# A change to a kernel

A Trainium2 kernel in Tile. Each change is traced through the code before it is run; then its result is given, and at the end why.

## The inputs

From the reference program:

~~~python
D_MODEL = 1024
BATCH = 1
SEQ = 2048
DEPTH = 1
DEC_BATCH = 8
DEC_SEQ = 16
PAST_LEN = 256
CHUNK = 64
MIX_WIDTH = D_MODEL
HG_WIDTH = MIX_WIDTH // 2
HG_HEAD_DIM = 128
HG_HEADS = HG_WIDTH // HG_HEAD_DIM
ATT_WIDTH = MIX_WIDTH - HG_WIDTH
ATT_HEAD_DIM = 64
ATT_HEADS = ATT_WIDTH // ATT_HEAD_DIM
LEFT_CHUNKS = 8
ATT_REACH = LEFT_CHUNKS * CHUNK
BAND = ATT_REACH + CHUNK
REL_CLIP = 128
N_REL = 2 * REL_CLIP + 1
D_FF = 4 * D_MODEL
IN_WIDTH = 4 * HG_WIDTH + 3 * ATT_WIDTH
SPLITS = [HG_WIDTH, 2 * HG_WIDTH, 3 * HG_WIDTH, 4 * HG_WIDTH,
          4 * HG_WIDTH + ATT_WIDTH, 4 * HG_WIDTH + 2 * ATT_WIDTH]
EPS = 1e-6
NEG = -1e30
kernel_name = 'hymba_hgrn2_chunkband_stream_step'
_drawn_inputs = setup_inputs
def setup_inputs(seed: int = 0) -> dict:
    key = jax.random.key(seed)
    ks = jax.random.split(key, 16)
    n = lambda k, shape, s: (jax.random.normal(k, shape, jnp.float32) * s)
    att_cache_len = min(ATT_REACH, PAST_LEN)
    return {
        'x_prompt': n(ks[0], (BATCH, SEQ, D_MODEL), 1.0),
        'x_sample': n(ks[1], (DEC_BATCH, DEC_SEQ, D_MODEL), 1.0),
        'state_hgrn': n(ks[2], (DEPTH, DEC_BATCH, HG_HEADS, HG_HEAD_DIM, HG_HEAD_DIM), 0.5),
        'cache_k': n(ks[3], (DEPTH, DEC_BATCH, att_cache_len, ATT_HEADS, ATT_HEAD_DIM), 1.0),
        'cache_v': n(ks[4], (DEPTH, DEC_BATCH, att_cache_len, ATT_HEADS, ATT_HEAD_DIM), 1.0),
        'lb_param': n(ks[5], (DEPTH, HG_WIDTH), 0.5),
        'norm1_g': 1.0 + n(ks[6], (DEPTH, D_MODEL), 0.1),
        'w_in': n(ks[7], (DEPTH, D_MODEL, IN_WIDTH), D_MODEL ** -0.5),
        'hg_norm_g': 1.0 + n(ks[8], (DEPTH, HG_WIDTH), 0.1),
        'rel_bias': n(ks[9], (DEPTH, ATT_HEADS, N_REL), 0.5),
        'att_norm_g': 1.0 + n(ks[10], (DEPTH, ATT_WIDTH), 0.1),
        'w_out': n(ks[11], (DEPTH, MIX_WIDTH, D_MODEL), MIX_WIDTH ** -0.5),
        'norm2_g': 1.0 + n(ks[12], (DEPTH, D_MODEL), 0.1),
        'w_up': n(ks[13], (DEPTH, D_MODEL, D_FF), D_MODEL ** -0.5),
        'w_down': n(ks[14], (DEPTH, D_FF, D_MODEL), 0.5 * D_FF ** -0.5),
        'final_norm_g': 1.0 + n(ks[15], (D_MODEL,), 0.1),
    }
def setup_inputs(seed=0):
    import zlib
    import numpy as np
    out = dict(_drawn_inputs(seed))
    spreads = {}
    factors = {}
    for name, (base, spread) in spreads.items():
        noise = np.random.default_rng([zlib.crc32(name.encode()), seed]).standard_normal(out[name].shape)
        drawn = base * np.exp(spread * noise) if base else spread * noise
        out[name] = __import__('jax').numpy.asarray(drawn.astype(out[name].dtype))
    for name, factor in factors.items():
        out[name] = (out[name] * factor).astype(out[name].dtype)
    return out
~~~

## The kernel

This version passes the check below. Parts that the changes do not touch are left out, as marked.

~~~python
from contextlib import ExitStack
import concourse.bass as bass
import concourse.tile as tile
from concourse import mybir
from concourse.masks import make_identity
from concourse._compat import with_exitstack
F32 = mybir.dt.float32
F32R = mybir.dt.float32r
BF16 = mybir.dt.bfloat16
U8 = mybir.dt.uint8
AF = mybir.ActivationFunctionType
ALU = mybir.AluOpType
PSUM = bass.MemoryType.PSUM
DRAM = bass.MemoryType.DRAM
P = 128
D = 1024
KT = D // P
NPT = 16
NTT = 17
HGH = 4
AH = 8
DFF = 4096
# ... lines 23 to 30 stand in the diff
    s = n // k
    return [(i * s, s) for i in range(k)]
class Ctx:
    pass
def consts(c, pool):
    nc = c.nc
# ... lines 37 to 40 left out
def gain_tile(c, pool, name, parts):
    t = pool.tile([P, D], F32, name=name)
    o = 0
    for a in parts:
        n = a.shape[-1]
        c.nc.sync.dma_start(out=t[:, o:o + n], in_=a.broadcast_to([P, n]))
        o += n
    return t
def rsq(c, ss, n, width, key=""):
    nc = c.nc
    r = c.small.tile([P, 8], F32, tag="r" + key, name="r", bufs=4)
    nc.gpsimd.tensor_scalar(out=r[:, :n], in0=ss, scalar1=1.0 / width, scalar2=EPS,
                            op0=ALU.mult, op1=ALU.add)
    nc.gpsimd.tensor_tensor(out=r[:, :n], in0=r[:, :n], in1=c.mhalf[:, :n], op=ALU.pow)
    return r
def sumsq(c, x, n, key=""):
    nc = c.nc
    junk = c.junk.tile([P, n], BF16, tag="junk" + key, name="junk")
    ss = c.small.tile([P, 1], F32, tag="ss" + key, name="ss", bufs=4)
    nc.scalar.activation(junk[:, :n], x, AF.Square, accum_out=ss)
    return ss
def rows(c, prompt, sample, t):
    return prompt[t * P:(t + 1) * P, :] if t < NPT else sample
def transpose_split(c, src, hi, lo, col, nk=KT):
    nc = c.nc
    for k0 in range(0, nk, 4):
        ps = c.ps_tx.tile([P, 4, P], F32, tag=c.ps_tx_tag, name="tx")
        for k in range(4):
            nc.tensor.transpose(ps[:, k, :], src[:, (k0 + k) * P:(k0 + k + 1) * P], c.ident)
        h = hi[:, k0:k0 + 4, col:col + P]
        nc.scalar.copy(h, ps)
        nc.vector.tensor_tensor(out=lo[:, k0:k0 + 4, col:col + P], in0=ps, in1=h.bitcast(F32),
                                op=ALU.subtract)
def norm_rows(c, x, g, out, key=""):
    r = rsq(c, sumsq(c, x, D, key), 1, D, key)
# ... lines 76 to 115 stand in the diff
    c.wraw = s.enter_context(c.tc.tile_pool(name="wraw", bufs=raws))
    c.wsp = s.enter_context(c.tc.tile_pool(name="wsp", bufs=bufs))
class W:
    def __init__(self, c, w, r0, c0, ncol=WC, nk=KT):
        nc = c.nc
        self.p = []
        pw = c.piece
        self.kp = kp = pw // ncol
        for k0 in range(0, nk, kp):
            raw = c.wraw.tile([P, pw], F32, tag="wraw", name="wraw")
            nc.sync.dma_start(
                out=raw.rearrange("p (k c) -> p k c", k=kp),
                in_=w[r0 + k0 * P:r0 + (k0 + kp) * P, c0:c0 + ncol].rearrange("(k p) c -> p k c", p=P))
            hi = c.wsp.tile([P, pw], F32R, tag="whi", name="whi")
            lo = c.wsp.tile([P, pw], F32R, tag="wlo", name="wlo")
            nc.scalar.copy(hi, raw)
            eng = nc.gpsimd if c.wcount % 3 == 2 else nc.vector
            c.wcount += 1
            eng.tensor_tensor(out=lo, in0=raw, in1=hi.bitcast(F32), op=ALU.subtract)
            self.p.append(tuple(x.rearrange("p (k c) -> p k c", k=kp) for x in (hi, lo)))
    def hi(self, k, s):
        return self.p[k // self.kp][0][:, k % self.kp, s]
    def lo(self, k, s):
        return self.p[k // self.kp][1][:, k % self.kp, s]
def mm3(c, ps, pairs):
    nc = c.nc
    n = len(pairs)
    for i, (lh, ll, rh, rl) in enumerate(pairs):
        nc.tensor.matmul(ps, lh, rh, start=(i == 0), stop=False)
# ... lines 145 to 151 stand in the diff
            ps = c.ps_mm.tile([P, 512], F32, tag="mm", name="mm")[:, :cn]
# ... lines 153 to 162 stand in the diff
        yield j, ps
def fm_cost(cs):
    return 0.01 * (cs.stop - cs.start)
def lower_bound(c, pool):
    nc = c.nc
    a = pool.tile([P, 4], F32, name="lb_a")
    e = pool.tile([P, 4], F32, name="lb_e")
    c.lb = pool.tile([P, 4], F32, name="lb")
    c.lb1 = pool.tile([P, 4], F32, name="lb1")
    nc.sync.dma_start(out=a, in_=c.lb_param.rearrange("o (h p) -> p (o h)", p=P))
    mx = pool.tile([P, 4], F32, name="lb_m")
    nc.vector.tensor_copy(mx, a)
    nc.vector.tensor_tensor(out=a, in0=a, in1=mx, op=ALU.subtract)
    nc.scalar.activation(e, a, AF.Exp)
    nc.vector.reciprocal(a, e)
# ... lines 178 to 218 stand in the diff
    ts = slice(j * P, (j + 1) * P)
    q, f, v, gate = g.q[:, :, ts], g.f[:, :, ts], g.v[j], g.gate[j]
    top = 16 if sample else P
    qp = c.hw.tile([P, HGH, P], F32, tag="qp", name="qp")
    ks = c.hw.tile([P, HGH, P], F32, tag="ks", name="ks")
    tp = c.hw.tile([P, HGH * P], F32, tag="tp", name="tp")
    sc = c.hw.tile([P, HGH, P], F32, tag="sc", name="sc")
    nc.vector.tensor_tensor(out=qp, in0=q, in1=f, op=ALU.mult)
    nc.scalar.activation(ks, f, AF.Copy, bias=1.0, scale=-1.0)
    ps = c.ps_sc.tile([P, HGH, P], F32, tag=f"sc{t % 2}", name="ps_sc")
    for h in range(HGH):
        nc.tensor.matmul(ps[:, h, :], ks[:, h, :], q[:, h, :], start=True, stop=True)
    nc.vector.tensor_tensor(out=sc, in0=ps, in1=c.ident[:, None, :].broadcast_to([P, HGH, P]), op=ALU.mult)
    tcur, B, off, lev = f, 1, 0, 0
    while B < top:
        n2 = P // (2 * B)
        ps = c.ps_sc.tile([P, HGH, P], F32, tag=f"sc{t % 2}", name="ps_sc")
        if B >= 32:
            for n in range(n2):
                s0, t0 = 2 * B * n, 2 * B * n + B
                for h in range(HGH):
                    nc.tensor.matmul(ps[s0:s0 + B, h, t0:t0 + B], ks[:, h, s0:s0 + B],
                                     qp[:, h, t0:t0 + B], start=True, stop=True)
                nc.scalar.copy(sc[s0:s0 + B, :, t0:t0 + B], ps[s0:s0 + B, :, t0:t0 + B])
        else:
            for h in range(HGH):
                nc.tensor.matmul(ps[:, h, :], ks[:, h, :], qp[:, h, :], start=True, stop=True)
            nc.vector.copy_predicated(sc, c.lmask[:, lev, None, :].broadcast_to([P, HGH, P]), ps)
        tv = tcur.rearrange("p h (n two) -> p h n two", two=2)
        if B == 1:
            qv = qp.rearrange("p h (n two) -> p h n two", two=2)[:, :, :, 1]
            kv = ks.rearrange("p h (n two) -> p h n two", two=2)[:, :, :, 0]
            nc.vector.tensor_tensor(out=qv, in0=qv, in1=tv[:, :, :, 0], op=ALU.mult)
# ... lines 252 to 264 left out
    ps = c.ps_st.tile([P, HGH, P], F32, tag="st", name="ps_kt")
# ... lines 266 to 289 left out
    else:
        for h in range(HGH):
            nc.tensor.matmul(po[:, h, :], sc[:, h, :], vv[:, h, :], start=True, stop=False)
            for b0 in range(0, 8, 4):
# ... lines 294 to 299 left out
                nc.vector.tensor_tensor(out=vm, in0=vv[:, h, None, :].broadcast_to([P, 4, P]),
                                        in1=c.brow[:, b0:b0 + 4, None].broadcast_to([P, 4, P]), op=ALU.mult)
# ... lines 302 to 304 left out
                pst = c.ps_st.tile([P, HGH, P], F32, tag="st", name="ps_st")
                nc.tensor.matmul(pst, kt[:, h, :], vm, start=True, stop=True)
                for b in range(4):
                    nc.vector.scalar_tensor_tensor(out=s0[:, b, :], in0=s0[:, b, :],
                                                   scalar=tcur[:, h, b0 + b:b0 + b + 1], in1=pst[:, b, :],
                                                   op0=ALU.mult, op1=ALU.add)
                nc.sync.dma_start(out=c.o_ss[b0:b0 + 4, h].rearrange("b k v -> k b v"), in_=s0)
                yield 0.375
    ss = c.small.tile([P, 4], F32, tag="ss4", name="ss4", bufs=4)
    junk = c.junk.tile([P, P], BF16, tag="junkh", name="junk")
    for h in range(HGH):
        nc.scalar.activation(junk, po[:, h, :], AF.Square, accum_out=ss[:, h:h + 1])
    r = rsq(c, ss, 4, 128, "h")
    ob = c.ob.tile([P, 512], F32, tag="ob", name="ob")
    for h in range(HGH):
        hs = slice(h * P, (h + 1) * P)
        nc.vector.scalar_tensor_tensor(out=ob[:, hs], in0=po[:, h, :], scalar=r[:, h:h + 1], in1=gate[:, hs],
                                       op0=ALU.mult, op1=ALU.mult)
    nc.gpsimd.dma_start(out=c.og[t * P:(t + 1) * P, 0:512], in_=ob)
    yield 2.0
def phase_hgrn(c):
    tc, nc = c.tc, c.nc
    with ExitStack() as s:
# ... lines 328 to 335 stand in the diff
        c.hw = pool("h_work", 2)
        c.ob = pool("h_ob", 1)
        c.smp = pool("h_smp", 1)
        c.ps_mm = pool("h_psmm", 2, space=PSUM)
        c.ps_tx, c.ps_tx_tag = pool("h_pstr", 2, space=PSUM), "tx"
        c.ps_sc = pool("h_pssc", 1, space=PSUM)
        c.ps_o = pool("h_pso", 1, space=PSUM)
        c.ps_st = pool("h_psst", 1, space=PSUM)
        lower_bound(c, cp)
        c.lmask = cp.tile([P, 5, P], U8, name="lmask")
        mf = c.xin.tile([P, D], F32, tag="x", name="mf")[:, :5 * P]
        nc.sync.dma_start(out=mf.rearrange("p (l t) -> p l t", l=5), in_=c.m_lev.rearrange("l s t -> s l t"))
        nc.vector.tensor_copy(c.lmask.rearrange("p l t -> p (l t)"), mf)
        c.brow = cp.tile([P, 8], F32, name="brow")
        nc.sync.dma_start(out=c.brow, in_=c.m_row)
        c.qm = [cp.tile([P, 4 * 144], F32, name=f"qm{i}") for i in range(2)]
# ... lines 352 to 369 stand in the diff
    nc.sync.dma_start(out=c.bias, in_=c.bias_p)
    nc.vector.tensor_scalar(out=c.bias, in0=c.bias, scalar1=-1.0, scalar2=None, op0=ALU.mult)
    nc.vector.memset(c.bias[0:64, :, 576:640], BIG)
    nc.vector.memset(c.bias[64:128, :, 0:64], BIG)
def att_finish(c, o, t):
    nc = c.nc
    r = rsq(c, sumsq(c, o, 512, "a"), 1, 512, "a")
    nc.vector.tensor_scalar(out=o, in0=o, scalar1=r[:, 0:1], scalar2=None, op0=ALU.mult)
    nc.gpsimd.dma_start(out=c.og[t * P:(t + 1) * P, 512:1024], in_=o)
def att_group(c, g, tiles):
    nc = c.nc
    tiles = [t for t in tiles if t < NPT]
# ... lines 382 to 388 stand in the diff
            k0 = 512 + j * P + P - Wn
            b0 = 640 - Wn
            halves = [(0, 0, Wn)] if Wn <= 512 else [(0, 0, 320), (1, 320, 320)]
            qc = slice(j * P, (j + 1) * P)
            pts = []
            for e in range(2):
                h = 2 * ft + e
                es = slice(64 * e, 64 * e + 64)
# ... lines 397 to 406 stand in the diff
                    Sv, bv, sv = S[:, :, :320], c.bias[:, h, :].rearrange("p (a b) -> p a b", a=2), \
                        s.rearrange("p (a b) -> p a b", a=2)
                else:
                    Sv, bv, sv = S[:, 0, :Wn], c.bias[:, h, b0:], s[:, :Wn]
                nc.vector.tensor_tensor_reduce(out=sv, in0=Sv, in1=bv, scale=1.0, scalar=3e38,
                                               op0=ALU.add, op1=ALU.min, accum_out=m)
                nc.scalar.activation(s[:, :Wn], s[:, :Wn], AF.Exp, bias=m, scale=-1.0,
                                     accum_out=rs[j][:, h:h + 1])
                pt = c.pt.tile([P, 5, P], F32, tag="pt", name="pt")
                for a in range(0, nk, 3):
                    n = min(3, nk - a)
                    ps = c.ps_tr.tile([P, 4, P], F32, tag="tr", name="tr")
                    for x in range(n):
                        nc.tensor.transpose(ps[:, x, :], s[:, (a + x) * P:(a + x + 1) * P], c.ident)
                    (nc.scalar.copy if a else nc.vector.tensor_copy)(pt[:, a:a + n, :], ps[:, :n, :])
                pts.append(pt)
            for x in range(nk):
                for e in range(2):
                    h = 2 * ft + e
                    nc.tensor.matmul(poT[64 * e:64 * e + 64, j, :], g.vt[i - nk + 1 + x][:, 64 * h:64 * h + 64],
                                     pts[e][:, x, :], start=(x == 0), stop=(x == nk - 1))
            if j == len(tiles) - 1:
                nc.scalar.copy(oT[:, :j + 1, ft, :], poT[:, :j + 1, :])
                g.done = ft + 1
            yield 3.5
    for j, i in enumerate(tiles):
        ps = c.ps_po.tile([P, 4, P], F32, tag="po", name="tr")
        for ft in range(4):
            nc.tensor.transpose(ps[:, ft, :], oT[:, j, ft, :], c.ident)
        rr = c.small.tile([P, AH], F32, tag="rr", name="rr", bufs=3)
        nc.vector.reciprocal(rr, rs[j])
        o = c.ob.tile([P, 512], F32, tag="oa", name="oa")
# ... lines 439 to 443 left out
def att_sample(c, qbd, kraw, vs):
# ... lines 445 to 448 left out
    oT = c.ob.tile([P, 4, P], F32, tag="oT", name="oT", bufs=1)
    for b in range(8):
        kc = c.smp.tile([P, 2, 512], F32, tag="kc", name="kc", bufs=2)
# ... lines 452 to 461 left out
        S = c.ps_s.tile([P, 512], F32, tag="S", name="S")
        for ft in range(4):
# ... lines 464 to 475 left out
        nc.vector.tensor_scalar(out=pz.rearrange("p a b -> p (a b)")[:, 0:256], in0=s[:, 0:256],
                                scalar1=rr, scalar2=None, op0=ALU.mult)
        nc.vector.tensor_scalar(out=pz[:, 2, 16 * b:16 * b + 16], in0=s[:, 256:272],
                                scalar1=rr, scalar2=None, op0=ALU.mult)
        ps = c.ps_tr.tile([P, 4, P], F32, tag="tr", name="tr")
        for x in range(3):
            nc.tensor.transpose(ps[:, x, :], pz[:, x, :], c.ident)
        pt = c.pt.tile([P, 5, P], F32, tag="pt", name="pt")
        nc.scalar.copy(pt[:, :3, :], ps[:, :3, :])
        po = c.ps_po.tile([P, 4, P], F32, tag="po", name="ps_os")[:, :, :32]
        for ft in range(4):
            for x in range(3):
                vv = vs if x == 2 else vc[:, x, :]
                nc.tensor.matmul(po[:, ft, :], vv[:, ft * P:(ft + 1) * P], pt[:, x, 32 * ft:32 * ft + 32],
                                 start=(x == 0), stop=(x == 2))
        for e in range(2):
            nc.vector.tensor_copy(oT[64 * e:64 * e + 64, :, 16 * b:16 * b + 16],
                                  po[64 * e:64 * e + 64, :, 16 * e:16 * e + 16])
        yield 1.0
    ps = c.ps_po.tile([P, 4, P], F32, tag="po", name="tr")
    for ft in range(4):
        nc.tensor.transpose(ps[:, ft, :], oT[:, ft, :], c.ident)
    o = c.ob.tile([P, 512], F32, tag="oa", name="oa")
    nc.scalar.copy(o, ps.rearrange("p a b -> p (a b)"))
    att_finish(c, o, NPT)
def k_rows_out(c, raw, tiles, ft):
    nc = c.nc
    js = [j for j, t in enumerate(tiles) if t >= NPT - 4]
    ps = c.ps_mm.tile([P, 4, P], F32, tag="mm", name="tr")
    for j in js:
        nc.tensor.transpose(ps[:, j, :], raw[:, j * P:(j + 1) * P], c.ident)
    kb = c.ob.tile([P, 4, P], F32, tag="ob", name="kb", bufs=1)
    nc.scalar.copy(kb[:, js[0]:js[-1] + 1, :], ps[:, js[0]:js[-1] + 1, :])
    for j in js:
# ... lines 510 to 610 stand in the diff
        c.sp = pool("a_s", 3)
        c.ps_mm = pool("a_psmm", 1, space=PSUM)
        c.ps_po = pool("a_pspo", 1, space=PSUM)
        c.ps_tx, c.ps_tx_tag = c.ps_mm, "mm"
        c.ps_tr = pool("a_pstr", 2, space=PSUM)
        c.ps_s = pool("a_pss", 2, space=PSUM)
        qbd = c.keep.tile([P, 4, 8, 32], F32, name="qbd")
# ... lines 618 to 634 stand in the diff
        def pool(name, bufs, **k):
            return s.enter_context(tc.tile_pool(name=name, bufs=bufs, **k))
        cp = pool("o_const", 1)
        wpools(c, s, 8)
        oTp = pool("o_oT", 2)
        yp = pool("o_y", 3)
        c.ob = pool("o_ob", 2)
        c.smp = pool("o_smp", 2)
        c.pt = pool("o_pt", 2)
        c.sp = pool("o_s", 2)
        c.ps_mm = pool("o_psmm", 2, space=PSUM)
        c.ps_tr = pool("o_pstr", 2, space=PSUM)
        c.ps_s = pool("o_pss", 1, space=PSUM)
        c.ps_po = pool("o_pspo", 1, space=PSUM)
        c.ps_tx, c.ps_tx_tag = pool("o_pstx", 2, space=PSUM), "tx"
        gc = gain_tile(c, cp, "gc", [c.hg_g, c.att_g])
        ws = [W(c, c.w_out, 0, ch * WC) for ch in range(D // WC)]
        def out_tiles():
            for t in range(NTT):
                if t == NPT:
                    while not done:
                        yield None
# ... lines 657 to 669 stand in the diff
                yield 1.0
        def sample():
            yield from att_sample(c, *c.sam)
            done.append(1)
        done = []
        weave(out_tiles(), 15.0, sample(), 8.0)
def phase_mlp(c):
    tc, nc = c.tc, c.nc
    GMAX = max(len(g) for g in GROUPS_M) * P
    FC = WC
    with ExitStack() as s:
        def pool(name, bufs, **k):
            return s.enter_context(tc.tile_pool(name=name, bufs=bufs, **k))
        cp = pool("m_const", 1)
        wpools(c, s, 4)
        hp = pool("m_h", 2)
# ... lines 686 to 688 left out
        c.ps_mm = pool("m_psmm", 6, space=PSUM)
        c.ps_tx, c.ps_tx_tag = pool("m_pstx", 2, space=PSUM), "tx"
        g2 = gain_tile(c, cp, "g2", [c.norm2_g])
        gf = gain_tile(c, cp, "gf", [c.final_g])
        def prepare(tiles, g):
            g.hi = hp.tile([P, KT, GMAX], F32R, tag="h_hi", name="h_hi")
            g.lo = hp.tile([P, KT, GMAX], F32R, tag="h_lo", name="h_lo")
            for j, t in enumerate(tiles):
                x2 = c.xin.tile([P, D], F32, tag="x", name="x2")
                nc.sync.dma_start(out=x2, in_=c.x1[t * P:(t + 1) * P, :])
                norm_rows(c, x2, g2, x2)
                transpose_split(c, x2, g.hi, g.lo, j * P)
                yield 1.0
        def mlp(tiles, g):
            n = len(tiles) * P
            ys = []
            for t in tiles:
                y = yp.tile([P, D], F32, tag="y", name="y")
                nc.sync.dma_start(out=y, in_=c.x1[t * P:(t + 1) * P, :])
                ys.append(y)
            for fc in range(DFF // FC):
# ... lines 710 to 716 stand in the diff
                    nc.vector.scalar_tensor_tensor(out=u2, in0=ps, scalar=0.0, in1=u2,
                                                   op0=ALU.max, op1=ALU.mult)
                    nc.scalar.copy(uh[:, f, cs], u2)
                    nc.vector.tensor_tensor(out=ul[:, f, cs], in0=u2, in1=uh.bitcast(F32)[:, f, cs],
                                            op=ALU.subtract)
                wd = [W(c, c.w_down, fc * FC, d0, ncol=512, nk=FC // P) for d0 in range(0, D, 512)]
                full = slice(0, 512)
                for j, y in enumerate(ys):
                    ts = slice(j * P, (j + 1) * P)
                    for dc, w in enumerate(wd):
                        ps = c.ps_mm.tile([P, 512], F32, tag="mm", name="mm")
                        mm3(c, ps, [(uh[:, k, ts], ul[:, k, ts], w.hi(k, full), w.lo(k, full))
                                    for k in range(FC // P)])
                        ysl = y[:, dc * 512:(dc + 1) * 512]
                        nc.vector.tensor_tensor(out=ysl, in0=ps, in1=ysl, op=ALU.add)
                yield 1.0
            for t, y in zip(tiles, ys):
                norm_rows(c, y, gf, y, "y")
                nc.gpsimd.dma_start(out=rows(c, c.y_p, c.y_s, t), in_=y)
        g = Ctx()
        run(prepare(GROUPS_M[0], g))
        for tiles, nxt in zip(GROUPS_M, GROUPS_M[1:] + [None]):
            if nxt is None:
                run(mlp(tiles, g))
            else:
                gn = Ctx()
                weave(mlp(tiles, g), 17.0, prepare(nxt, gn), len(nxt))
                g = gn
@with_exitstack
def hymba_kernel(ctx, tc, x_prompt, x_sample, state_hgrn, cache_k, cache_v, lb_param, norm1_g, w_in,
                 hg_norm_g, bias_p, bias_s, att_norm_g, w_out, norm2_g, w_up, w_down, final_norm_g,
                 m_lev, m_row,
                 y_p, y_s, o_sp, o_kp, o_vp, o_ss, o_ks, o_vs, phases=7, dbg=None):
    c = Ctx()
    c.tc, c.nc = tc, tc.nc
    c.x_prompt, c.x_sample, c.state_in = x_prompt, x_sample, state_hgrn
    c.cache_k, c.cache_v, c.lb_param, c.w_in = cache_k, cache_v, lb_param, w_in
    c.hg_g, c.bias_p, c.bias_s, c.att_g, c.w_out = hg_norm_g, bias_p, bias_s, att_norm_g, w_out
    c.norm2_g, c.w_up, c.w_down, c.final_g = norm2_g, w_up, w_down, final_norm_g
    c.m_lev, c.m_row = m_lev, m_row
    c.y_p, c.y_s, c.o_sp, c.o_kp, c.o_vp, c.o_ss, c.o_ks, c.o_vs = y_p, y_s, o_sp, o_kp, o_vp, o_ss, o_ks, o_vs
    c.wcount = 0
    def pool(name, bufs, **k):
# ... lines 760 to 777 stand in the diff
_OUTS = [(2048, 1024), (128, 1024), (4, 128, 128), (512, 512), (512, 512),
         (8, 4, 128, 128), (128, 512), (128, 512)]
def _layout(inp):
    import numpy as np
    f = lambda a, *s: np.ascontiguousarray(np.asarray(a)).reshape(*s)
# ... lines 783 to 790 left out
    return [
        ("x_prompt", f(inp["x_prompt"], 2048, 1024)),
        ("x_sample", f(inp["x_sample"], 128, 1024)),
# ... lines 794 to 797 left out
        ("norm1_g", f(inp["norm1_g"], 1, 1024)),
        ("w_in", f(inp["w_in"], 1024, 3584)),
# ... lines 800 to 811 left out
def kernel(**inputs):
# ... lines 813 to 825 left out
    y_p, y_s, sp, kp, vp, ss, ks, vs = (r[f"out_{i}"] for i in range(len(_OUTS)))
# ... lines 827 to 829 left out
~~~

## The check

Each version is built for the chip and then run in the instruction-level simulator with its race detector on. The run must end, and the outputs must be finite and agree with the reference within bounds. A version can fail by a data race, a semaphore race, a deadlock, NaN or inf, wrong values, a read of memory that it has not written, or a refusal by the build. The simulator fills memory that was never written with NaN and refuses most reads of bytes that still belong to an earlier tile. Tile gives a tile its slot at its first write; tiles of one tag take their slots in the order in which the code first writes them, while other ready work may be reordered; a deadlock over slots is found when the kernel is built.

## Change 1, to the kernel above

~~~diff
--- before.py
+++ after.py
@@ -23,8 +23,7 @@
 EPS = 1e-6
 BIG = 1e30
 WC = 256
-GROUPS_H = [[0, 1, 2, 16], [3, 4, 5, 6], [7, 8, 9, 10], [11, 12, 13], [14, 15]]
-GROUPS_A = [[0, 1, 16], [2, 3, 4], [5, 6, 7], [8, 9, 10], [11, 12, 13], [14, 15]]
+GROUPS = [[0, 1, 16], [2, 3, 4], [5, 6, 7], [8, 9, 10], [11, 12, 13], [14, 15]]
 GROUPS_M = [list(range(0, 6)), list(range(6, 12)), list(range(12, 17))]
 def splits(n):
     k = -(-n // 512)
@@ -76,40 +75,40 @@
     c.nc.vector.scalar_tensor_tensor(out=out, in0=x, scalar=r[:, 0:1], in1=g,
                                      op0=ALU.mult, op1=ALU.mult)
 def weave(a, na, b, nb):
-    da = db = 0.0
-    live_a = live_b = True
-    stuck = False
-    while live_a or live_b:
-        if live_a and not stuck and (not live_b or da * nb <= db * na):
-            try:
-                w = next(a)
-                if w is None:
-                    stuck = True
-                else:
-                    da += w
-            except StopIteration:
-                live_a = False
-        else:
-            stuck = False
-            try:
-                db += next(b)
-            except StopIteration:
-                live_b = False
+    done = [0.0, 0.0]
+    live = [True, True]
+    turn = None
+    while any(live):
+        i = turn if turn is not None else int(done[0] * nb > done[1] * na)
+        turn = None
+        if not live[i]:
+            i = 1 - i
+        try:
+            w = next((a, b)[i])
+            if w is None:
+                turn = 1 - i
+            else:
+                done[i] += w
+        except StopIteration:
+            live[i] = False
 def run(gen):
     for _ in gen:
         pass
-def build_hT(c, pool, tiles, out):
-    nc = c.nc
-    n = len(tiles) * P
-    hi = pool.tile([P, KT, n], F32R, tag="hT_hi", name="hT_hi")
-    lo = pool.tile([P, KT, n], F32R, tag="hT_lo", name="hT_lo")
-    out.extend((hi, lo))
-    for j, t in enumerate(tiles):
+class HT:
+    def __init__(self, c, tiles):
+        n = len(tiles) * P
+        self.c, self.tiles, self.next = c, tiles, 0
+        self.hi = c.hTp.tile([P, KT, n], F32R, tag="hT_hi", name="hT_hi")
+        self.lo = c.hTp.tile([P, KT, n], F32R, tag="hT_lo", name="hT_lo")
+    def add(self):
+        c, j = self.c, self.next
+        if j == len(self.tiles):
+            return
+        self.next += 1
         x = c.xin.tile([P, D], F32, tag="x", name="x")
-        nc.sync.dma_start(out=x, in_=rows(c, c.x_prompt, c.x_sample, t))
+        c.nc.sync.dma_start(out=x, in_=rows(c, c.x_prompt, c.x_sample, self.tiles[j]))
         norm_rows(c, x, c.g1, x)
-        transpose_split(c, x, hi, lo, j * P)
-        yield 1.0
+        transpose_split(c, x, self.hi, self.lo, j * P)
 def wpools(c, s, bufs, piece=1024, raws=2):
     c.piece = piece
     c.junk = s.enter_context(c.tc.tile_pool(name="junk", bufs=1))
@@ -145,7 +144,7 @@
         nc.tensor.matmul(ps, lh, rl, start=False, stop=False)
         nc.tensor.matmul(ps, ll, rh, start=False, stop=(i == n - 1))
 def proj_fm(c, w, hT, n):
-    hi, lo = hT
+    hi, lo = hT.hi, hT.lo
     for f in range(WC // P):
         fs = slice(f * P, (f + 1) * P)
         for c0, cn in splits(n):
@@ -153,10 +152,10 @@
             cs = slice(c0, c0 + cn)
             mm3(c, ps, [(w.hi(k, fs), w.lo(k, fs), hi[:, k, cs], lo[:, k, cs]) for k in range(KT)])
             yield f, cs, ps
-def proj_tm(c, w, hT, ntile):
-    hi, lo = hT
+def proj_tm(c, w, hT, js):
+    hi, lo = hT.hi, hT.lo
     full = slice(0, WC)
-    for j in range(ntile):
+    for j in js:
         ts = slice(j * P, (j + 1) * P)
         ps = c.ps_mm.tile([P, 512], F32, tag="mm", name="mm")[:, :WC]
         mm3(c, ps, [(hi[:, k, ts], lo[:, k, ts], w.hi(k, full), w.lo(k, full)) for k in range(KT)])
@@ -178,41 +177,61 @@
     nc.vector.tensor_tensor(out=e, in0=e, in1=a, op=ALU.mult)
     nc.vector.tensor_tensor(out=c.lb, in0=e, in1=e, op=ALU.subtract)
     nc.vector.tensor_scalar(out=c.lb1, in0=c.lb, scalar1=-1.0, scalar2=1.0, op0=ALU.mult, op1=ALU.add)
-def hgrn_proj(c, tiles, g):
-    nc = c.nc
-    n = len(tiles) * P
-    hT = []
-    yield from build_hT(c, c.hTp, tiles, hT)
-    g.q = c.hp.tile([P, HGH, n], F32, tag="q", name="q")
-    g.f = c.hp.tile([P, HGH, n], F32, tag="f", name="f")
-    g.v = [c.hv.tile([P, 512], F32, tag="v", name="v") for _ in tiles]
-    g.gate = [c.hv.tile([P, 512], F32, tag="gate", name="gate") for _ in tiles]
-    for ch in range(2):
-        w = W(c, c.w_in, 0, 1024 + ch * WC)
-        for j, ps in proj_tm(c, w, hT, len(tiles)):
-            nc.scalar.copy(g.v[j][:, ch * WC:(ch + 1) * WC], ps)
-            yield 2.6
-    for ch in range(2):
-        w = W(c, c.w_in, 0, 1536 + ch * WC)
-        for j, ps in proj_tm(c, w, hT, len(tiles)):
-            sg = c.sig.tile([P, 512], F32, tag="sig", name="sig")[:, :WC]
-            nc.scalar.activation(sg, ps, AF.Sigmoid)
-            nc.vector.tensor_tensor(out=g.gate[j][:, ch * WC:(ch + 1) * WC], in0=ps, in1=sg, op=ALU.mult)
-            yield 2.6
-    for ch in range(2):
-        w = W(c, c.w_in, 0, 512 + ch * WC)
-        for f, cs, ps in proj_fm(c, w, hT, n):
-            h = ch * 2 + f
-            sg = c.sig.tile([P, 512], F32, tag="sig", name="sig")[:, :cs.stop - cs.start]
-            nc.scalar.activation(sg, ps, AF.Sigmoid)
-            nc.vector.tensor_scalar(out=g.f[:, h, cs], in0=sg, scalar1=c.lb1[:, h:h + 1],
-                                    scalar2=c.lb[:, h:h + 1], op0=ALU.mult, op1=ALU.add)
-            yield fm_cost(cs)
-    for ch in range(2):
-        w = W(c, c.w_in, 0, ch * WC)
-        for f, cs, ps in proj_fm(c, w, hT, n):
-            nc.scalar.copy(g.q[:, ch * 2 + f, cs], ps)
-            yield fm_cost(cs)
+def hgrn_proj(c, gs):
+    nc = c.nc
+    hT = HT(c, GROUPS[0])
+    for gi, g in enumerate(gs):
+        tiles = GROUPS[gi]
+        n = len(tiles) * P
+        nxt = None
+        g.v = [c.hv.tile([P, 512], F32, tag="v", name="v") for _ in tiles]
+        def tok(w, dst, ch, sig, pre=None, post=None):
+            for j in range(len(tiles)):
+                if pre:
+                    pre()
+                for _, ps in proj_tm(c, w, hT, [j]):
+                    d = dst[j][:, ch * WC:(ch + 1) * WC]
+                    if sig:
+                        sg = c.sig.tile([P, 512], F32, tag="sig", name="sig")[:, :WC]
+                        nc.scalar.activation(sg, ps, AF.Sigmoid)
+                        nc.vector.tensor_tensor(out=d, in0=ps, in1=sg, op=ALU.mult)
+                    else:
+                        nc.scalar.copy(d, ps)
+                    yield 2.6
+        w = W(c, c.w_in, 0, 1024)
+        yield from tok(w, g.v, 0, False, pre=hT.add)
+        g.q = c.hp.tile([P, HGH, n], F32, tag="q", name="q")
+        g.f = c.hp.tile([P, HGH, n], F32, tag="f", name="f")
+        for ch in range(2):
+            w = W(c, c.w_in, 0, 512 + ch * WC)
+            for f, cs, ps in proj_fm(c, w, hT, n):
+                h = ch * 2 + f
+                sg = c.sig.tile([P, 512], F32, tag="sig", name="sig")[:, :cs.stop - cs.start]
+                nc.scalar.activation(sg, ps, AF.Sigmoid)
+                nc.vector.tensor_scalar(out=g.f[:, h, cs], in0=sg, scalar1=c.lb1[:, h:h + 1],
+                                        scalar2=c.lb[:, h:h + 1], op0=ALU.mult, op1=ALU.add)
+                yield fm_cost(cs)
+        for ch in range(2):
+            w = W(c, c.w_in, 0, ch * WC)
+            for f, cs, ps in proj_fm(c, w, hT, n):
+                nc.scalar.copy(g.q[:, ch * 2 + f, cs], ps)
+                yield fm_cost(cs)
+        w = W(c, c.w_in, 0, 1024 + WC)
+        yield from tok(w, g.v, 1, False)
+        g.gate = [c.hv.tile([P, 512], F32, tag="gate", name="gate") for _ in tiles]
+        for ch in range(2):
+            w = W(c, c.w_in, 0, 1536 + ch * WC)
+            if ch and gi + 1 < len(gs):
+                nxt = HT(c, GROUPS[gi + 1])
+            k = 0
+            for cost in tok(w, g.gate, ch, True):
+                if nxt and k:
+                    nxt.add()
+                    cost += 1.0
+                k += 1
+                yield cost
+        g.ready = True
+        hT = nxt
 def hgrn_tile(c, g, j, t):
     nc = c.nc
     sample = t == NPT
@@ -328,8 +347,6 @@
         def pool(name, bufs, **k):
             return s.enter_context(tc.tile_pool(name=name, bufs=bufs, **k))
         cp = pool("h_const", 1)
-        wpools(c, s, 4)
-        c.hTp = pool("h_hT", 1)
         c.hp = pool("h_proj", 2)
         c.hv = pool("h_v", 8)
         c.sig = pool("h_sig", 2)
@@ -352,18 +369,16 @@
         for x in c.qm:
             nc.gpsimd.memset(x, 0.0)
         c.state = cp.tile([P, HGH, P], F32, name="state")
-        def scan(g, tiles):
-            for j, t in enumerate(tiles):
-                yield from hgrn_tile(c, g, j, t)
-        g = Ctx()
-        run(hgrn_proj(c, GROUPS_H[0], g))
-        for tiles, nxt in zip(GROUPS_H, GROUPS_H[1:] + [None]):
-            if nxt is None:
-                run(scan(g, tiles))
-            else:
-                g2 = Ctx()
-                weave(hgrn_proj(c, nxt, g2), 21.7 * len(nxt), scan(g, tiles), 9.0 * len(tiles))
-                g = g2
+        gs = [Ctx() for _ in GROUPS]
+        for g in gs:
+            g.ready = False
+        def scan():
+            for g, tiles in zip(gs, GROUPS):
+                while not g.ready:
+                    yield None
+                for j, t in enumerate(tiles):
+                    yield from hgrn_tile(c, g, j, t)
+        weave(hgrn_proj(c, gs), 21.7, scan(), 9.0)
 def att_bias(c, pool):
     nc = c.nc
     c.bias = pool.tile([P, AH, 640], F32, name="bias")
@@ -382,7 +397,10 @@
     oT = c.ob.tile([P, 3, 4, P], F32, tag="oT", name="oT", bufs=1)
     rs = [c.small.tile([P, AH], F32, tag=f"rsum{j}", name="rs") for j in range(len(tiles))]
     for ft in range(4):
+        while g.nk <= ft or (ft >= 2 and not g.nv):
+            yield None
         poT = c.ps_po.tile([P, 4, P], F32, tag="po", name="ps_oT")
+        q, ql = g.q[ft]
         for j, i in enumerate(tiles):
             nk = min(i, 4) + 1
             Wn = nk * P
@@ -397,10 +415,8 @@
                 S = c.ps_s.tile([P, 2, 512], F32, tag="S", name="S")
                 for (bk, o, n) in halves:
                     kc = slice(k0 + o, k0 + o + n)
-                    nc.tensor.matmul(S[:, bk, :n], g.qs[ft][:, e, qc], c.KH[ft][:, e, kc],
-                                     start=True, stop=False)
-                    nc.tensor.matmul(S[:, bk, :n], g.qs[ft][es, e, qc], c.KL[ft][es, kc],
-                                     start=False, stop=True)
+                    nc.tensor.matmul(S[:, bk, :n], q[:, e, qc], c.K[ft][:, e, kc], start=True, stop=False)
+                    nc.tensor.matmul(S[:, bk, :n], ql[es, qc], c.K[ft][es, e, kc], start=False, stop=True)
                 s = c.sp.tile([P, 640], F32, tag="s", name="s")
                 m = c.small.tile([P, 1], F32, tag="m", name="m", bufs=4)
                 if len(halves) == 2:
@@ -510,101 +526,99 @@
         t = tiles[j]
         dst = c.o_kp[(t - 12) * P:(t - 11) * P, :] if t < NPT else c.o_ks
         nc.sync.dma_start(out=dst[:, ft * P:(ft + 1) * P], in_=kb[:, j, :])
+def att_proj(c, gs):
+    nc = c.nc
+    GMAX = max(len(x) for x in GROUPS) * P
+    qbd, ksam, vsam = c.sam
+    hT = HT(c, GROUPS[0])
+    vt = {}
+    for gi, g in enumerate(gs):
+        tiles = GROUPS[gi]
+        prv = gs[gi - 1] if gi else None
+        n = len(tiles) * P
+        npr = len([t for t in tiles if t < NPT]) * P
+        past = min(512, tiles[0] * P)
+        shift = prv.npr if prv else 0
+        sample = NPT in tiles
+        kout = any(t >= NPT - 4 for t in tiles)
+        nxt = None
+        g.npr, g.vt = npr, vt
+        for t in tiles:
+            vt[t] = c.vp.tile([P, 512], F32, tag="vt", name="vt") if t < NPT else vsam
+        w = W(c, c.w_in, 0, 3072)
+        for j, t in enumerate(tiles):
+            hT.add()
+            for _, ps in proj_tm(c, w, hT, [j]):
+                nc.scalar.copy(vt[t][:, 0:WC], ps)
+                yield 2.6
+        for ch in range(2):
+            w = W(c, c.w_in, 0, 2048 + ch * WC)
+            for f, cs, ps in proj_fm(c, w, hT, n):
+                ft = ch * 2 + f
+                q = c.qp_.tile([P, 2, GMAX], F32R, tag="qd", name="qd")
+                ql = c.qp_.tile([P, GMAX], F32R, tag="ql", name="ql")
+                g.q[ft] = (q, ql)
+                for e in range(2):
+                    src = slice(64 * e, 64 * e + 64)
+                    oth = slice(64 - 64 * e, 128 - 64 * e)
+                    nc.scalar.activation(q[src, e, :npr], ps[src, :npr], AF.Copy, scale=-0.125)
+                    nc.vector.scalar_tensor_tensor(
+                        out=ql[src, :npr], in0=ps[src, :npr], scalar=-0.125,
+                        in1=q.bitcast(F32)[src, e, :npr], op0=ALU.mult, op1=ALU.subtract)
+                    nc.scalar.activation(q[oth, e, :npr], ps[src, :npr], AF.Copy, scale=-0.125)
+                    if sample:
+                        nc.scalar.activation(
+                            qbd[src, ft, :, 16 * e:16 * e + 16],
+                            ps[src, npr:npr + P].rearrange("p (b t) -> p b t", b=8), AF.Copy, scale=-0.125)
+                yield fm_cost(cs)
+        for ch in range(2):
+            w = W(c, c.w_in, 0, 2560 + ch * WC)
+            for f, cs, ps in proj_fm(c, w, hT, n):
+                ft = ch * 2 + f
+                while prv and prv.done <= ft:
+                    yield None
+                K = c.K[ft]
+                if shift:
+                    for o in range(512 - past, 512, shift):
+                        m = min(shift, 512 - o)
+                        nc.vector.tensor_copy(K[:, :, o:o + m], K.bitcast(F32)[:, :, o + shift:o + shift + m])
+                kc = slice(512, 512 + npr)
+                for e in range(2):
+                    src = slice(64 * e, 64 * e + 64)
+                    oth = slice(64 - 64 * e, 128 - 64 * e)
+                    nc.scalar.copy(K[src, e, kc], ps[src, :npr])
+                    nc.vector.tensor_tensor(out=K[oth, e, kc], in0=ps[src, :npr],
+                                            in1=K.bitcast(F32)[src, e, kc], op=ALU.subtract)
+                if kout:
+                    raw = c.krp.tile([P, GMAX], F32, tag="kraw", name="kraw")
+                    nc.scalar.copy(raw[:, :n], ps)
+                    k_rows_out(c, raw, tiles, ft)
+                    if sample:
+                        nc.gpsimd.tensor_copy(ksam[:, ft, :], raw[:, npr:npr + P])
+                g.nk = ft + 1
+                yield fm_cost(cs)
+        w = W(c, c.w_in, 0, 3072 + WC)
+        if gi + 1 < len(gs):
+            nxt = HT(c, GROUPS[gi + 1])
+        for j, t in enumerate(tiles):
+            for _, ps in proj_tm(c, w, hT, [j]):
+                nc.scalar.copy(vt[t][:, WC:2 * WC], ps)
+            if t >= NPT - 4:
+                nc.sync.dma_start(out=c.o_vp[(t - 12) * P:(t - 11) * P, :] if t < NPT else c.o_vs, in_=vt[t])
+            if nxt and j:
+                nxt.add()
+            yield 3.6
+        g.nv = True
+        hT = nxt
 def phase_att(c):
     tc, nc = c.tc, c.nc
-    with ExitStack() as s:
-        c.ob = s.enter_context(tc.tile_pool(name="a_ob", bufs=2))
-        c.pt = s.enter_context(tc.tile_pool(name="a_pt", bufs=3))
-        c.sp = s.enter_context(tc.tile_pool(name="a_s", bufs=3))
-        c.ps_mm = s.enter_context(tc.tile_pool(name="a_psmm", bufs=1, space=PSUM))
-        c.ps_po = s.enter_context(tc.tile_pool(name="a_pspo", bufs=1, space=PSUM))
-        c.ps_tx, c.ps_tx_tag = c.ps_mm, "mm"
-        c.ps_tr = s.enter_context(tc.tile_pool(name="a_pstr", bufs=2, space=PSUM))
-        c.ps_s = s.enter_context(tc.tile_pool(name="a_pss", bufs=2, space=PSUM))
-        qbd = c.keep.tile([P, 4, 8, 32], F32, name="qbd")
-        ksam = c.keep.tile([P, 4, P], F32, name="ksam")
-        vsam = c.keep.tile([P, 512], F32, name="vsam")
-        att_prompt(c, qbd, ksam, vsam)
-        c.sam = (qbd, ksam, vsam)
-def att_proj(c, tiles, g, prv):
-    nc = c.nc
-    GMAX = max(len(x) for x in GROUPS_A) * P
-    n = len(tiles) * P
-    npr = len([t for t in tiles if t < NPT]) * P
-    past = min(512, tiles[0] * P)
-    shift = prv.npr if prv else 0
-    sample = NPT in tiles
-    kout = any(t >= NPT - 4 for t in tiles)
-    qbd, ksam, vsam = c.sam
-    g.npr, g.qs, g.done = npr, [None] * 4, 0
-    g.vt = dict(prv.vt) if prv else {}
-    hT = []
-    yield from build_hT(c, c.hTp, tiles, hT)
-    for t in tiles:
-        g.vt[t] = c.vp.tile([P, 512], F32, tag="vt", name="vt") if t < NPT else vsam
-    for ch in range(2):
-        w = W(c, c.w_in, 0, 3072 + ch * WC)
-        for j, ps in proj_tm(c, w, hT, len(tiles)):
-            nc.scalar.copy(g.vt[tiles[j]][:, ch * WC:(ch + 1) * WC], ps)
-            yield 2.6
-    for t in tiles:
-        if t >= NPT - 4:
-            nc.sync.dma_start(out=c.o_vp[(t - 12) * P:(t - 11) * P, :] if t < NPT else c.o_vs, in_=g.vt[t])
-    for ch in range(2):
-        w = W(c, c.w_in, 0, 2048 + ch * WC)
-        for f, cs, ps in proj_fm(c, w, hT, n):
-            ft = ch * 2 + f
-            g.qs[ft] = q = c.qp_.tile([P, 2, GMAX], F32R, tag="qs", name="qs")
-            for e in range(2):
-                src = slice(64 * e, 64 * e + 64)
-                oth = slice(64 - 64 * e, 128 - 64 * e)
-                nc.scalar.activation(q[src, e, :npr], ps[src, :npr], AF.Copy, scale=-0.125)
-                nc.vector.scalar_tensor_tensor(
-                    out=q[oth, e, :npr], in0=ps[src, :npr], scalar=-0.125,
-                    in1=q.bitcast(F32)[src, e, :npr], op0=ALU.mult, op1=ALU.subtract)
-                if sample:
-                    nc.scalar.activation(
-                        qbd[src, ft, :, 16 * e:16 * e + 16],
-                        ps[src, npr:npr + P].rearrange("p (b t) -> p b t", b=8), AF.Copy, scale=-0.125)
-            yield fm_cost(cs)
-    for ch in range(2):
-        w = W(c, c.w_in, 0, 2560 + ch * WC)
-        for f, cs, ps in proj_fm(c, w, hT, n):
-            ft = ch * 2 + f
-            while prv and prv.done <= ft:
-                yield None
-            KH, KL = c.KH[ft], c.KL[ft]
-            if shift:
-                for o in range(512 - past, 512, shift):
-                    m = min(shift, 512 - o)
-                    nc.vector.tensor_copy(KH[:, :, o:o + m], KH.bitcast(F32)[:, :, o + shift:o + shift + m])
-                    nc.vector.tensor_copy(KL[:, o:o + m], KL.bitcast(F32)[:, o + shift:o + shift + m])
-            kc = slice(512, 512 + npr)
-            for e in range(2):
-                src = slice(64 * e, 64 * e + 64)
-                oth = slice(64 - 64 * e, 128 - 64 * e)
-                nc.scalar.copy(KH[src, e, kc], ps[src, :npr])
-                nc.scalar.copy(KH[oth, e, kc], ps[src, :npr])
-                nc.vector.tensor_tensor(out=KL[src, kc], in0=ps[src, :npr],
-                                        in1=KH.bitcast(F32)[src, e, kc], op=ALU.subtract)
-            if kout:
-                raw = c.krp.tile([P, GMAX], F32, tag="kraw", name="kraw")
-                nc.scalar.copy(raw[:, :n], ps)
-                k_rows_out(c, raw, tiles, ft)
-                if sample:
-                    nc.gpsimd.tensor_copy(ksam[:, ft, :], raw[:, npr:npr + P])
-            yield fm_cost(cs)
-def phase_att(c):
-    tc, nc = c.tc, c.nc
-    GMAX = max(len(x) for x in GROUPS_A) * P
+    GMAX = max(len(x) for x in GROUPS) * P
     with ExitStack() as s:
         def pool(name, bufs, **k):
             return s.enter_context(tc.tile_pool(name=name, bufs=bufs, **k))
         cp = pool("a_const", 1)
-        wpools(c, s, 7, 512, 3)
-        c.hTp = pool("a_hT", 1)
-        c.qp_ = pool("a_q", 6)
-        c.vp = pool("a_v", 8)
+        c.qp_ = pool("a_q", 5)
+        c.vp = pool("a_v", 10)
         c.krp = pool("a_kr", 1)
         c.ob = pool("a_ob", 2)
         c.pt = pool("a_pt", 3)
@@ -618,17 +632,14 @@
         c.sam = (qbd, c.keep.tile([P, 4, P], F32, name="ksam"), c.keep.tile([P, 512], F32, name="vsam"))
         nc.gpsimd.memset(qbd, 0.0)
         att_bias(c, cp)
-        c.KH = [cp.tile([P, 2, 512 + GMAX], F32R, name=f"KH{i}") for i in range(4)]
-        c.KL = [cp.tile([P, 512 + GMAX], F32R, name=f"KL{i}") for i in range(4)]
-        g = Ctx()
-        run(att_proj(c, GROUPS_A[0], g, None))
-        for tiles, nxt in zip(GROUPS_A, GROUPS_A[1:] + [None]):
-            if nxt is None:
-                run(att_group(c, g, tiles))
-            else:
-                g2 = Ctx()
-                weave(att_proj(c, nxt, g2, g), 17.0 * len(nxt), att_group(c, g, tiles), 14.5 * len(tiles))
-                g = g2
+        c.K = [cp.tile([P, 2, 512 + GMAX], F32R, name=f"K{i}") for i in range(4)]
+        gs = [Ctx() for _ in GROUPS]
+        for g in gs:
+            g.nk, g.nv, g.done, g.q = 0, False, 0, [None] * 4
+        def att():
+            for g, tiles in zip(gs, GROUPS):
+                yield from att_group(c, g, tiles)
+        weave(att_proj(c, gs), 17.0, att(), 14.5)
 def phase_out(c):
     tc, nc = c.tc, c.nc
     with ExitStack() as s:
@@ -657,13 +668,14 @@
                 og = c.xin.tile([P, D], F32, tag="x", name="og")
                 nc.sync.dma_start(out=og, in_=c.og[t * P:(t + 1) * P, :])
                 nc.gpsimd.tensor_tensor(out=og, in0=og, in1=gc, op=ALU.mult)
-                ohi = oTp.tile([P, KT, P], F32R, tag="ohi", name="ohi")
-                olo = oTp.tile([P, KT, P], F32R, tag="olo", name="olo")
-                transpose_split(c, og, ohi, olo, 0)
+                oT = Ctx()
+                oT.hi = oTp.tile([P, KT, P], F32R, tag="ohi", name="ohi")
+                oT.lo = oTp.tile([P, KT, P], F32R, tag="olo", name="olo")
+                transpose_split(c, og, oT.hi, oT.lo, 0)
                 y = yp.tile([P, D], F32, tag="y", name="y")
                 nc.sync.dma_start(out=y, in_=rows(c, c.x_prompt, c.x_sample, t))
                 for ch, w in enumerate(ws):
-                    for _, ps in proj_tm(c, w, (ohi, olo), 1):
+                    for _, ps in proj_tm(c, w, oT, [0]):
                         ys = y[:, ch * WC:(ch + 1) * WC]
                         nc.vector.tensor_tensor(out=ys, in0=ps, in1=ys, op=ALU.add)
                 nc.gpsimd.dma_start(out=c.x1[t * P:(t + 1) * P, :], in_=y)
@@ -710,7 +722,7 @@
                 wu = W(c, c.w_up, 0, fc * FC)
                 uh = up.tile([P, FC // P, GMAX], F32R, tag="uh", name="uh")
                 ul = up.tile([P, FC // P, GMAX], F32R, tag="ul", name="ul")
-                for f, cs, ps in proj_fm(c, wu, (g.hi, g.lo), n):
+                for f, cs, ps in proj_fm(c, wu, g, n):
                     cn = cs.stop - cs.start
                     u2 = wp.tile([P, 384], F32, tag="u2", name="u2")[:, :cn]
                     nc.scalar.activation(u2, ps, AF.Relu)
@@ -760,18 +772,21 @@
         return ctx.enter_context(tc.tile_pool(name=name, bufs=bufs, **k))
     const = pool("const", 1)
     dram = pool("dram", 1, space=DRAM)
-    c.xin = pool("xin", 2)
+    c.xin = pool("xin", 3)
     c.small = pool("small", 2)
     consts(c, const)
     c.og = dram.tile([NTT * P, D], F32, name="og") if dbg is None else dbg
-    if phases & 3:
-        c.g1 = gain_tile(c, const, "g1", [norm1_g])
-    if phases & 1:
-        phase_hgrn(c)
     c.x1 = dram.tile([NTT * P, D], F32, name="x1")
     with tc.tile_pool(name="keep", bufs=1) as c.keep:
+        with ExitStack() as s:
+            c.g1 = gain_tile(c, s.enter_context(tc.tile_pool(name="g1p", bufs=1)), "g1", [norm1_g])
+            wpools(c, s, 7, 512, 3)
+            c.hTp = s.enter_context(tc.tile_pool(name="hT", bufs=1))
+            if phases & 1:
+                phase_hgrn(c)
+            if phases & 2:
+                phase_att(c)
         if phases & 2:
-            phase_att(c)
             phase_out(c)
     if phases & 4:
         phase_mlp(c)
~~~

### Trace

1. Hunks in order.
 - `GROUPS` replaces `GROUPS_H`/`GROUPS_A`; the largest group is now 3 tiles, 384 columns.
 - `weave` is rewritten with a `turn` variable. Class `HT` replaces `build_hT`: tags `hT_hi`/`hT_lo`, and one row tile per `add()`.
 - `proj_fm`/`proj_tm` take an object with `.hi/.lo`, and `proj_tm` takes a list `js`.
 - `hgrn_proj` covers all groups in one generator and starts the next group's `HT` during the second gate pass.
 - `phase_hgrn` loses its own `wpools` and `hTp`. One `scan()` waits on `g.ready`.
 - `att_group` waits on `g.nk`/`g.nv` and reads `(q, ql)` and `c.K`.
 - `att_proj` is rewritten: `qd`, `ql`, merged `K`, `vt` in two halves, next `HT` during the last v pass. Pools `a_q` 5, `a_v` 10.
 - `phase_out` and `phase_mlp` pass objects.
 - The top level has `xin` 3, `g1p`, shared `wpools(c, s, 7, 512, 3)`, and pool `hT` with bufs=1 across both phases.

2. `weave`. The old code gave `b` one turn after a None from `a`; now either side may yield None. Can both yield None for ever? hgrn: proj never yields None, so scan's None hands over and proj moves. Attention: proj waits for `prv.done > ft`; att waits for `g.nk > ft` or `g.nv`. Before proj reaches group gi's K pass, group gi-1 has already set nk=4 and nv=True, so att on gi-1 can run. When proj has ended, every flag is set. No endless Python loop.

3. Score arithmetic. K writes: `K[src, e]` holds the high part; `K[oth, e]` holds `ps[src] - K[src, e]`, the low part. q holds the high part on both halves, and `ql[src]` its remainder. First matmul over 128 partitions: qh·kh + qh·kl. Second over `es`: ql·kh. These are the same three products as before. Row starts are 0 and 64, the same for lhsT and rhs (`ql[es]`, `K[ft][es, e]`). Both PSUM and SBUF inputs of the subtract start on `src`, and it has only one PSUM input. Closed.

4. K shift. Group 1: shift = prv.npr = 256, past = 256, so o=256, m=256: columns 512..767 move to 256..511. Group 2: past=512, shift=384: o=0, m=384 copies 384..767; o=384, m=128 copies 768..895. Those sources hold group 1's 384 columns. Right, and gated by `prv.done`.

5. Space. hgrn: weights 40 KiB become 6+28=34; hT 32 becomes 24; q/f 32 becomes 24; xin +4. `keep` adds at most 8. It shrinks. Attention, bytes: q +4608, vt +4096, xin +4096, `junkh` +256, KL −14336: net −1280. In out and mlp g1 gives back 4096 and xin takes 4096. Closed.

6. hgrn ordering. Group 0 of scan starts once ready, then runs until 9·done[0] ≤ 21.7·done[1], so scan lags about one group. `hp` has 2 bufs per tag, so q of group 2 needs scan of group 0 ended, which is emitted by then. `v` and `gate` with 8 slots hold two groups of 3. This holds.

7. `hT` slot in hgrn. `for cost in tok(...)`: k=0 after j=0, k=1 after j=1, where `nxt.add()` runs, before the j=2 matmuls are emitted. Pool `hT` has bufs=1, so the new `hT_hi`'s first write, `nc.scalar.copy(h, ps)` in `transpose_split`, cannot take its slot until the old `hT_hi` is released, after j=2's matmuls. Do those depend on the blocked copy? Here `c.ps_tx` is its own pool with 2 slots, both filled by the two `tx` tiles of one add. The j=2 product needs only an `mm` slot from a different pool of 2, and its earlier users drain through sigmoid and multiply. `sig` has 2 slots, freed the same way. The matmuls are ready work and may be placed ahead, the old hT frees, and the copy goes on. No cycle here.

8. The same question in attention. The pools: `c.ps_mm = pool("a_psmm", 1, space=PSUM)` and `c.ps_tx, c.ps_tx_tag = c.ps_mm, "mm"`. Transposes and projections share one slot of one tag. (po 1 + tr 2 + S 2×2 banks + mm 1 = 8 banks, so the count really is one.)
 Group 0, `tiles = [0, 1, 16]`, last pass with `w = W(c, c.w_in, 0, 3072 + WC)` and `nxt = HT(c, GROUPS[1])`:
 - j=0: mm tile, copy to vt, no add.
 - j=1: mm tile, copy, then `if nxt and j: nxt.add()`. That writes a `tx` tile of tag `mm`, with 4 transposes into the only slot. Its readers are `nc.scalar.copy(h, ps)`, writing the new `hT_hi`, and the subtract, writing the new `hT_lo`.
 - The second `tx` tile (k0=4) also comes before j=2.
 - j=2: `proj_tm(c, w, hT, [2])` needs tag `mm` again and reads the old hi and lo.

9. Follow the waits. The new `hT_hi` needs the old one released (one slot); that release waits for j=2's matmuls, its last readers. Those matmuls write an `mm` tile that comes after both `tx` tiles in the code's write order. The first `tx` tile keeps the slot until the copy into new `hT_hi` has run. So copy → old hT release → j=2 matmuls → `mm` slot → copy. Could the scheduler place j=2's tile first? Tiles of one tag are first written in code order, so it could not. Could the copy take a slot elsewhere? `hTp` is `tile_pool(name="hT", bufs=1)`, same tag. The cycle is closed, with no timing in it.

10. Did the old code avoid this? `build_hT` ran at the start of the next group, after every projection of the former, so all old readers were already in front of the new `tx` tiles. The move of `add()` before the last reader is what closes the loop.

11. Remaining places. `vt` with 10 slots: tile 10 takes tile 0's slot, last read by attention tile 4 in group 1, which `prv.done` puts ahead. `qd` with 5: ft1 of the next group waits for ft0's reads in `att_group`, which use only `po`, `S` and `tr` PSUM tiles; no `mm`. `oT.hi/.lo` in `phase_out` and `g.hi/.lo` in mlp exist under those names. `hT.add()` after the last tile returns at once.

12. Weighing. Arithmetic, space and the hgrn phase hold. The attention phase meets a slot cycle between the single `mm` PSUM slot and the single `hT_hi` slot at group 0, j=1, certain on every schedule. The scheduler is expected to find no placeable instruction while building, so the forecast is a deadlock.

Verdict before the run: it deadlocks (chance of passing: 4 in 100).

### Result

The version deadlocked.

~~~text
DeadlockException: Deadlock detected!
Tile x_8828 (needed by I-8829, InstDMACopy from kernel.py::109) is waiting for a slot of tag 'x' (without tag= or offset=, a tile's tag is its name) of pool 'xin' (bufs=3); all of that tag's slots are held by x_7811, x_7861, x_7911.
Tile whi_7907 (needed by I-7909, InstTensorCopy from kernel.py::130) is waiting for a slot of tag 'whi' (without tag= or offset=, a tile's tag is its name) of pool 'wsp' (bufs=7); all of that tag's slots are held by whi_7735, whi_7741, whi_7747, whi_7753, whi_7889, whi_7895, whi_7901.
Tile wraw_8170 (needed by I-8171, InstDMACopy from kernel.py::125) is waiting for a slot of tag 'wraw' (without tag= or offset=, a tile's tag is its name) of pool 'wraw' (bufs=3); all of that tag's slots are held by wraw_7905, wraw_8158, wraw_8164.
Tile tx_7827 (needed by I-7828, InstMatmult from kernel.py::68) is waiting for a slot of tag 'mm' of pool 'a_psmm' (bufs=1); all of that tag's slots are held by tx_7820.
Tile hT_hi_7757 (needed by I-7825, InstTensorCopy from kernel.py::70) is waiting for a slot of tag 'hT_hi' (without tag= or offset=, a tile's tag is its name) of pool 'hT' (bufs=1); all of that tag's slots are held by hT_hi_7063.
If the tiles on a line above must be live at the same time, raise bufs= for their tag or give some of them another tag.
  line 838, in kernel: with tile.TileContext(nc) as tc:
~~~

## Trying a fix

Steps 8 and 9 found it: tx_7820 is the first `tx` tile of the early `nxt.add()`, holding the only `mm` slot; hT_hi_7757 is the next group's tile, waiting on hT_hi_7063. The x, whi and wraw lines follow from that. The add must follow the last product.

~~~diff
--- before.py
+++ after.py
@@ -606,5 +606,5 @@
             if t >= NPT - 4:
                 nc.sync.dma_start(out=c.o_vp[(t - 12) * P:(t - 11) * P, :] if t < NPT else c.o_vs, in_=vt[t])
-            if nxt and j:
+            if nxt and j == len(tiles) - 1:
                 nxt.add()
             yield 3.6
~~~

Every matmul on the old `hT` now precedes the first new `tx` tile in `mm` order, so its release needs nothing behind that tile. One row tile is still prepared early; the next group's `hT.add()` calls supply the rest before their products. No space is added. The remaining risk is a later attention fault that the deadlock hid, such as in the merged `K` or the five `qd` slots; recounting those found none. Chance of passing: 83 in 100.

The patched version passed the check.

The run confirms the slot cycle and the forecast: the patched version passes the check, though it was not run on a chip. It cures the fault without taking back the change. It gives up one early row tile in each group of three that has a successor; the rest come through `hT.add()` at the next group's start. `hgrn_proj` also adds before its last product, but its transposes have a PSUM pool of their own, so nothing there needs mending for this cycle.

## Why change 1 failed

The deciding rule is the check's: a tile takes its slot at its first write, and tiles of one tag are first written in code order. Two tags with one slot each, `mm` and `hT_hi`, were safe together while `build_hT` wrote its first column after the old group's last product. The single `mm` slot stays in the patched version and is harmless in that order.

On a chip. The build stops while the instructions are being ordered, so no program exists and nothing reaches a chip.

The trace in hindsight. The forecast before the run was right, and steps 8 and 9 decided it.

Step 4 is false in "Those sources hold group 1's 384 columns". The sources are columns 384 to 895, 512 in all: 384 to 511 hold tile 1 of group 0, and 512 to 895 hold group 1. The shift is still right.

Step 6 ("which is emitted by then") rested on yields of `hgrn_tile` that are partly left out. The message names no PSUM pool of the hgrn phase, which fits step 7. Step 12's "group 0, j=1" fits the first early `add()`, but the message does not give the group. The byte sums of step 5 recount correctly.

To carry over. When a prefetch of the next group's tile moves ahead of the last reads of the current one, check whether the new tile must take the slot of the current one, as it must under a tag with bufs=1 or one whose other slots are all held. If so, follow whether the remaining readers need another slot, here the single PSUM `mm` slot, that the prefetch already holds.
